# Normalisation, router and residual-seed stretch between the output projection and the expert loop: half-row u2 hand-off, new PSUM bank assignment, earlier seeding of the output accumulators

A Trainium2 kernel in raw Bass, reviewed for correctness before it was run.

## The reference

~~~python
import math
import jax, jax.numpy as jnp
from jax import lax
import numpy as np
D_MODEL = 1024
BATCH = 1
SEQ = 256
DEPTH = 1
POOL_WINDOWS = (2, 4, 8, 16)
POOL_WIDTH = D_MODEL // 2
POOL_GROUP = POOL_WIDTH // len(POOL_WINDOWS)
HEAD_DIM = 64
ATTN_GROUPS = ((128, 1), (512, 4), (2048, 16))
HEADS_PER_GROUP = 4
N_HEADS = HEADS_PER_GROUP * len(ATTN_GROUPS)
ATTN_WIDTH = N_HEADS * HEAD_DIM
ATTN_OUT_WIDTH = HEADS_PER_GROUP * HEAD_DIM
ATTN_BLOCK = 128
ROT_DIM = HEAD_DIM // 4
ROPE_THETA = 500000.0
N_BRANCHES = 2
IN_WIDTH = POOL_WIDTH + 3 * ATTN_WIDTH + N_BRANCHES * D_MODEL
N_EXPERTS = 32
TOP_K = 4
D_EXPERT = D_MODEL
SWIGLU_ALPHA = 1.702
SWIGLU_LIMIT = 7.0
MOE_BLOCK = 256
DN_ALPHA = (2.0 * DEPTH) ** 0.25
DN_BETA = (8.0 * DEPTH) ** -0.25
LN_EPS = 1e-5
NEG_INF = -1e30
kernel_name = "hybrid_pool_dilated_attn_moe_deepnorm_adaln"
def layer_norm(x, g=None, b=None):
    xf = x.astype(jnp.float32)
    mu = jnp.mean(xf, axis=-1, keepdims=True)
    var = jnp.mean(jnp.square(xf - mu), axis=-1, keepdims=True)
    y = (xf - mu) * lax.rsqrt(var + LN_EPS)
    if g is not None:
        y = y * g.astype(jnp.float32) + b.astype(jnp.float32)
    return y.astype(x.dtype)
def pool_mixer(xp, pool_w, pool_scale):
    B, S, _ = xp.shape
    G = len(POOL_WINDOWS)
    xf = xp.reshape(B, S, G, POOL_GROUP).astype(jnp.float32)
    cs = jnp.cumsum(xf, axis=1)
    cs0 = jnp.concatenate([jnp.zeros_like(cs[:, :1]), cs], axis=1)
    t = jnp.arange(S)
    means = []
    for g, w in enumerate(POOL_WINDOWS):
        c_g = cs0[:, :, g]
        lo = jnp.concatenate([jnp.zeros((B, w - 1, POOL_GROUP), jnp.float32),
                              c_g[:, :S - w + 1]], axis=1)
        cnt = jnp.minimum(t + 1, w).astype(jnp.float32)[None, :, None]
        means.append((c_g[:, 1:] - lo) / cnt)
    mixed = (jnp.stack(means, axis=2) - xf).astype(xp.dtype)
    y = jnp.einsum('bsgc,gcd->bsgd', mixed, pool_w).reshape(B, S, POOL_WIDTH)
    return y * pool_scale
def partial_rotary(x, positions):
    half = ROT_DIM // 2
    inv_freq = jnp.power(ROPE_THETA, -jnp.arange(half, dtype=jnp.float32) * (2.0 / ROT_DIM))
    ang = positions.astype(jnp.float32)[..., None] * inv_freq
    cos = jnp.cos(ang)[:, :, None, :]
    sin = jnp.sin(ang)[:, :, None, :]
    xf = x.astype(jnp.float32)
    x1, x2 = xf[..., :half], xf[..., half:ROT_DIM]
    out = jnp.concatenate([x1 * cos - x2 * sin, x2 * cos + x1 * sin, xf[..., ROT_DIM:]], axis=-1)
    return out.astype(x.dtype)
def dilated_window_attention(q, k, v, window, dilation):
    B, S, H, E = q.shape
    n_back = window // dilation
    L = S // dilation
    nb = -(-L // ATTN_BLOCK)
    Lp = nb * ATTN_BLOCK
    def to_blocks(a):
        a = a.reshape(B, L, dilation, H, E).transpose(0, 2, 1, 3, 4)
        a = jnp.pad(a, ((0, 0), (0, 0), (0, Lp - L), (0, 0), (0, 0)))
        return a.reshape(B, dilation, nb, ATTN_BLOCK, H, E)
    def with_prev(a):
        prev = jnp.pad(a[:, :, :-1], ((0, 0), (0, 0), (1, 0), (0, 0), (0, 0), (0, 0)))
        return jnp.concatenate([prev, a], axis=3)
    qb = to_blocks(q)
    kk = with_prev(to_blocks(k))
    vv = with_prev(to_blocks(v))
    s = jnp.einsum('bdnqhe,bdnkhe->bdnhqk', qb, kk,
                   preferred_element_type=jnp.float32) * (E ** -0.5)
    qi = jnp.arange(ATTN_BLOCK)[:, None]
    kj = jnp.arange(2 * ATTN_BLOCK)[None, :]
    dist = ATTN_BLOCK + qi - kj
    band = (dist >= 0) & (dist <= n_back)
    has_prev = (jnp.arange(nb)[:, None, None] > 0) | (kj[None] >= ATTN_BLOCK)
    mask = band[None] & has_prev
    s = jnp.where(mask[None, None, :, None], s, NEG_INF)
    m = jnp.max(s, axis=-1, keepdims=True)
    p = jnp.exp(s - m)
    den = jnp.sum(p, axis=-1, keepdims=True)
    o = jnp.einsum('bdnhqk,bdnkhe->bdnqhe', p.astype(v.dtype), vv,
                   preferred_element_type=jnp.float32)
    o = o / jnp.swapaxes(den, 3, 4)
    lse = jnp.swapaxes((m + jnp.log(den))[..., 0], 3, 4)
    o = o.reshape(B, dilation, Lp, H, E)[:, :, :L].transpose(0, 2, 1, 3, 4).reshape(B, S, H, E)
    lse = lse.reshape(B, dilation, Lp, H)[:, :, :L].transpose(0, 2, 1, 3).reshape(B, S, H)
    return o, lse
def clamped_swiglu_expert(xb, wg, bg, wu, bu, wd, bd):
    g = xb @ wg + bg
    up = xb @ wu + bu
    g = jnp.minimum(g, SWIGLU_LIMIT)
    up = jnp.clip(up, -SWIGLU_LIMIT, SWIGLU_LIMIT)
    h = g * jax.nn.sigmoid(SWIGLU_ALPHA * g) * (up + 1.0)
    return h @ wd + bd
def moe_ffn(u, w_router, b_router, w_gate, b_gate, w_up, b_up, w_down, b_down):
    B, S, D = u.shape
    N = B * S
    A = N * TOP_K
    xt = u.reshape(N, D)
    logits = (xt @ w_router).astype(jnp.float32) + b_router.astype(jnp.float32)
    top_val, top_idx = lax.top_k(logits, TOP_K)
    probs = jax.nn.softmax(top_val, axis=-1)
    eid = top_idx.reshape(A).astype(jnp.int32)
    tid = jnp.arange(A, dtype=jnp.int32) // TOP_K
    wgt = probs.reshape(A)
    order = jnp.argsort(eid)
    se = eid[order]
    counts = jax.ops.segment_sum(jnp.ones((A,), jnp.int32), eid, num_segments=N_EXPERTS)
    offsets = jnp.cumsum(counts) - counts
    padded = (counts + MOE_BLOCK - 1) // MOE_BLOCK * MOE_BLOCK
    pad_ends = jnp.cumsum(padded)
    pad_offsets = pad_ends - padded
    dest = pad_offsets[se] + jnp.arange(A, dtype=jnp.int32) - offsets[se]
    nblk = -(-A // MOE_BLOCK) + N_EXPERTS
    P = nblk * MOE_BLOCK
    row_tok = jnp.full((P,), N, jnp.int32).at[dest].set(tid[order])
    row_w = jnp.zeros((P,), jnp.float32).at[dest].set(wgt[order])
    blk_exp = jnp.minimum(jnp.searchsorted(pad_ends, jnp.arange(nblk) * MOE_BLOCK, side='right'),
                          N_EXPERTS - 1).astype(jnp.int32)
    xpad = jnp.concatenate([xt, jnp.zeros((1, D), xt.dtype)], axis=0)
    xs = xpad[row_tok].reshape(nblk, MOE_BLOCK, D)
    def expert_block(args):
        xb, e = args
        return clamped_swiglu_expert(xb, w_gate[e], b_gate[e], w_up[e], b_up[e], w_down[e], b_down[e])
    ys = lax.map(expert_block, (xs, blk_exp)).reshape(P, D)
    out = jax.ops.segment_sum(ys.astype(jnp.float32) * row_w[:, None], row_tok,
                              num_segments=N + 1)[:N]
    return out.astype(u.dtype).reshape(B, S, D)
def setup_inputs(seed: int = 0) -> dict:
    key = jax.random.key(seed)
    ks = jax.random.split(key, 26)
    nrm = lambda k, shape, s: jax.random.normal(k, shape, jnp.float32) * s
    Dd, L = D_MODEL, DEPTH
    G = len(POOL_WINDOWS)
    x = jax.random.normal(ks[0], (BATCH, SEQ, Dd), jnp.float32)
    c = jax.random.normal(ks[1], (BATCH, Dd), jnp.float32)
    offs = jax.random.randint(ks[2], (BATCH, 1), 0, 4096, jnp.int32)
    positions = (jnp.arange(SEQ, dtype=jnp.int32)[None, :] + offs).astype(jnp.int32)
    return {
        "x": x,
        "c": c,
        "positions": positions,
        "w_ada": nrm(ks[3], (L, Dd, 6 * Dd), 0.1 * Dd ** -0.5),
        "b_ada": nrm(ks[4], (L, 6 * Dd), 0.01),
        "w_in": nrm(ks[5], (L, Dd, IN_WIDTH), Dd ** -0.5),
        "pool_w": nrm(ks[6], (L, G, POOL_GROUP, POOL_GROUP), POOL_GROUP ** -0.5),
        "pool_scale": 1.0 + nrm(ks[7], (L, POOL_WIDTH), 0.1),
        "w_pool_out": nrm(ks[8], (L, POOL_WIDTH, Dd), POOL_WIDTH ** -0.5),
        "w_attn_out": nrm(ks[9], (L, ATTN_OUT_WIDTH, Dd), ATTN_OUT_WIDTH ** -0.5),
        "w_o": nrm(ks[10], (L, Dd, Dd), DN_BETA * Dd ** -0.5),
        "ln1_g": 1.0 + nrm(ks[11], (L, Dd), 0.02),
        "ln1_b": nrm(ks[12], (L, Dd), 0.02),
        "w_router": nrm(ks[13], (L, Dd, N_EXPERTS), Dd ** -0.5),
        "b_router": nrm(ks[14], (L, N_EXPERTS), 0.01),
        "w_gate": nrm(ks[15], (L, N_EXPERTS, Dd, D_EXPERT), Dd ** -0.5),
        "b_gate": nrm(ks[16], (L, N_EXPERTS, D_EXPERT), 0.01),
        "w_up": nrm(ks[17], (L, N_EXPERTS, Dd, D_EXPERT), Dd ** -0.5),
        "b_up": nrm(ks[18], (L, N_EXPERTS, D_EXPERT), 0.01),
        "w_down": nrm(ks[19], (L, N_EXPERTS, D_EXPERT, Dd), DN_BETA * D_EXPERT ** -0.5),
        "b_down": nrm(ks[20], (L, N_EXPERTS, Dd), 0.01),
        "ln2_g": 1.0 + nrm(ks[21], (L, Dd), 0.02),
        "ln2_b": nrm(ks[22], (L, Dd), 0.02),
    }
def reference(x, c, positions, w_ada, b_ada, w_in, pool_w, pool_scale, w_pool_out, w_attn_out,
              w_o, ln1_g, ln1_b, w_router, b_router, w_gate, b_gate, w_up, b_up, w_down, b_down,
              ln2_g, ln2_b):
    B, S, D = x.shape
    splits = [POOL_WIDTH, POOL_WIDTH + ATTN_WIDTH, POOL_WIDTH + 2 * ATTN_WIDTH,
              POOL_WIDTH + 3 * ATTN_WIDTH, POOL_WIDTH + 3 * ATTN_WIDTH + D_MODEL]
    for l in range(DEPTH):
        ada = jax.nn.silu(c) @ w_ada[l] + b_ada[l]
        shift1, scale1, gate1, shift2, scale2, gate2 = jnp.split(ada[:, None, :], 6, axis=-1)
        u = layer_norm(x) * (1.0 + scale1) + shift1
        proj = u @ w_in[l]
        xp, q, k, v, g_p, g_a = jnp.split(proj, splits, axis=-1)
        pool_y = pool_mixer(xp, pool_w[l], pool_scale[l])
        q = partial_rotary(q.reshape(B, S, N_HEADS, HEAD_DIM), positions)
        k = partial_rotary(k.reshape(B, S, N_HEADS, HEAD_DIM), positions)
        v = v.reshape(B, S, N_HEADS, HEAD_DIM)
        outs, lses = [], []
        for gi, (window, dilation) in enumerate(ATTN_GROUPS):
            hs = slice(gi * HEADS_PER_GROUP, (gi + 1) * HEADS_PER_GROUP)
            o, lse = dilated_window_attention(q[:, :, hs], k[:, :, hs], v[:, :, hs], window, dilation)
            outs.append(o)
            lses.append(lse)
        mix_w = jax.nn.softmax(jnp.stack(lses, axis=0), axis=0)
        attn = jnp.sum(mix_w[..., None] * jnp.stack(outs, axis=0), axis=0)
        attn = attn.reshape(B, S, ATTN_OUT_WIDTH).astype(x.dtype)
        merged = (jax.nn.sigmoid(g_p) * (pool_y @ w_pool_out[l])
                  + jax.nn.sigmoid(g_a) * (attn @ w_attn_out[l]))
        mix = merged @ w_o[l]
        x = layer_norm(DN_ALPHA * x + (1.0 + gate1) * mix, ln1_g[l], ln1_b[l])
        u2 = layer_norm(x) * (1.0 + scale2) + shift2
        ffn = moe_ffn(u2, w_router[l], b_router[l], w_gate[l], b_gate[l], w_up[l], b_up[l],
                      w_down[l], b_down[l])
        x = layer_norm(DN_ALPHA * x + (1.0 + gate2) * ffn, ln2_g[l], ln2_b[l])
    return x
_drawn_inputs = setup_inputs
def setup_inputs(seed=0):
    import zlib
    import numpy as np
    out = dict(_drawn_inputs(seed))
    spreads = {}
    factors = {'b_router': 3.385,
     'b_gate': 22.614,
     'b_up': 33.017,
     'b_down': 8.0,
     'ln2_g': 7.593,
     'ln2_b': 7.795}
    for name, (base, spread) in spreads.items():
        noise = np.random.default_rng([zlib.crc32(name.encode()), seed]).standard_normal(out[name].shape)
        drawn = base * np.exp(spread * noise) if base else spread * noise
        out[name] = __import__('jax').numpy.asarray(drawn.astype(out[name].dtype))
    for name, factor in factors.items():
        out[name] = (out[name] * factor).astype(out[name].dtype)
    return out
~~~

## The kernel before

This version passed the check below.

Parts that the change does not touch are left out, as marked.

~~~python
import math
from contextlib import ExitStack
import numpy as np
import concourse.bass as bass
from concourse import mybir
F32 = mybir.dt.float32
BF16 = mybir.dt.bfloat16
I32 = mybir.dt.int32
U32 = mybir.dt.uint32
ALU = mybir.AluOpType
ACT = mybir.ActivationFunctionType
AX = mybir.AxisListType
P = 128
D = 1024
S = 256
NT = S // P
KT = D // P
HALF = 512
POOL_WIDTH = D // 2
POOL_WINDOWS = (2, 4, 8, 16)
PG = len(POOL_WINDOWS)
HEAD_DIM = 64
GROUPS = ((128, 1), (512, 4), (2048, 16))
NG = len(GROUPS)
HEAD_SLOTS = 4
ATTN_WIDTH = NG * HEAD_SLOTS * HEAD_DIM
QT = ATTN_WIDTH // P
ROT_DIM = HEAD_DIM // 4
ROPE_THETA = 500000.0
NE = 32
TOP_K = 4
CAP = 64
CHUNKS = S // CAP - 1
SWIGLU_ALPHA = 1.702
SWIGLU_LIMIT = 7.0
DN_ALPHA = 2.0 ** 0.25
LN_EPS = 1e-5
NEG_INF = -1e30
SLOT = 4096
SLOTS = 8
FRONT_SLOTS = 6
UNITS = 6
BODY = 4
TURNS = NE // BODY
DVE_KT = 6
FRONT = [("ada", 0), ("ada", 1), ("ada", 2), ("ada", 3), ("in", 1), ("in", 2), ("in", 3), ("ada", 4),
# ... lines 47 to 49 left out
IN_COLS = [(0, 512), (512, 1024), (1024, 1536), (1536, 2048), (2048, 2560), (2560, 2816)] + \
          [(2816 + 512 * j, 3328 + 512 * j) for j in range(4)]
SLOT_OF = {u: n % FRONT_SLOTS for n, u in enumerate(FRONT)}
TURN_OF = {u: n // FRONT_SLOTS + 1 for n, u in enumerate(FRONT)}
FILLS = [sum(n % FRONT_SLOTS == s for n in range(len(FRONT))) if s < FRONT_SLOTS else 0 for s in range(SLOTS)]
RING = [6, 7, 2, 3, 4, 5, 0, 1]
C_IDENT, C_PERM, C_TRI = 0, 128, 256
C_RANKS, C_EXPERTS, C_PICK, C_RCNT = 384, 448, 480, 512
C_FREQ, C_EPS, C_DROP1, C_DROP2, C_ONE = 576, 577, 578, 579, 580
N_CONST = 581
PADDED = NE + 2
TWO_PI_PARTS = []
# ... lines 62 to 66 left out
ROUND = 1.5 * 2.0 ** 23
# ... lines 68 to 98 left out
def layer_kernel(nc, x, c, positions, w_ada, b_ada, w_in, pool_w, pool_scale, w_pool_out, w_attn_out, w_o,
# ... lines 100 to 102 left out
    with ctx:
        def sb(name, shape, dt=F32):
            return ctx.enter_context(nc.sbuf_tensor(name, shape, dt))
        def sem(name):
            return ctx.enter_context(nc.semaphore(name))
# ... lines 108 to 160 left out
        pick_rows = small[:, 86:102].bitcast(BF16)
        logits = view(attn_region, 0, 64).rearrange("p (t e) -> p t e", t=NT)
        top_v = view(attn_region, 64, 16).rearrange("p (t k) -> p t k", t=NT)
        top_i = view(attn_region, 80, 16, U32).rearrange("p (t k) -> p t k", t=NT)
# ... lines 165 to 170 left out
        chosen = view(attn_region, 520, 32, BF16).rearrange("p (t e) -> p t e", t=NT)
        b_router_sb = router_w[0:1, KT, :]
        tri_bf = view(attn_region, 584, 64, BF16)
        chosen_f = terms[:, :, 0, :]
        u2_parts = view(gate_region, 0, 3072, BF16).rearrange("p (m t n) -> p m t n", m=3, t=NT)
        y = view(gate_region, 3072, HALF)
        gate_min = view(gate_region, 3584, HALF)
        x_sel = view(feat_region, 0, 1024).rearrange("p (b k r) -> p b k r", b=2, k=KT)
        h = view(feat_region, 1024, HALF)
        h_t = view(feat_region, 1536, HALF).rearrange("p (c n) -> p c n", c=4)
        sig = view(acc_region, 0, HALF)
        up_c = view(acc_region, 512, HALF)
        scatter_t = view(ln_tok, 0, 1024).rearrange("p (b m t) -> p b m t", b=2, m=4)
        scatter = view(row_region, 0, NT * 192).rearrange("p (t r) -> p t r", t=NT)
        pick_tok = view(row_region, 384, 128, BF16).rearrange("p (b t r) -> p b t r", b=2, t=NT)
        pick_bias = view(row_region, 512, 64, BF16, parts=96).rearrange("p (b r) -> p b r", b=2)
        late_rank = view(row_region, 576, 2).rearrange("p (t r) -> p t r", t=NT)
        scaled_ident = view(row_region, 640, P)
        gate2_halves = view(row_region, 1024, HALF)
        y_late = view(ln_tok, 1024, HALF)
        ident = const[:, C_IDENT:C_IDENT + P]
        ranks = const[:, C_RANKS:C_RANKS + CAP]
        one = const[:, C_ONE:C_ONE + 1]
        eps = const[:, C_EPS:C_EPS + 1]
        bank = [ctx.enter_context(nc.psum_tensor(f"bank{b}", [P, HALF], F32)) for b in range(8)]
        T_BANKS = (4, 0, 1)
        G_BANK, U_BANK, Y_BANK, M_BANK = bank[4], bank[5], bank[6], bank[7]
        def slot(s):
            return ring[:, s * SLOT:(s + 1) * SLOT]
        def unit_view(u):
            s = slot(SLOT_OF[u])
            if u[0] in ("ada", "in"):
                n = HALF if u[0] == "ada" else IN_COLS[u[1]][1] - IN_COLS[u[1]][0]
# ... lines 204 to 307 left out
        JOB_GATES = len(jobs)
        jobs += [(("in", 6 + n // 2), n % 2) for n in range(8)]
        JOB_POOL = len(jobs)
# ... lines 311 to 316 left out
        def _(sp):
            for t in range(NT):
                sp.dma_start(x_tok[:, t, :], x[0, t * P:(t + 1) * P, :]).then_inc(ld_x[t], 16)
            sp.wait_ge(raw_cleared, 1)
            for m in range(3):
                sp.dma_start(b_ada_raw[32 * m:32 * m + 12, :],
                             b_ada[0].rearrange("(j n) -> j n", j=12)).then_inc(ld_b_ada, 16)
            def wait_used(u):
                if u[0] == "ada" and u[1] < 4:
                    sp.wait_ge(acc_read, u[1] + 1)
                elif u[0] == "ada":
                    sp.wait_ge(acc_ready, u[1] + 1)
                elif u[0] == "in":
                    sp.wait_ge(job_done, max(n for n, (v, _) in enumerate(jobs) if v == u) + 1)
                elif u[0] == "o":
                    sp.wait_ge(mix_done, 2 * NT)
                else:
                    sp.wait_ge(branch_done, KT // 2)
            for n, u in enumerate(FRONT):
                if n >= FRONT_SLOTS:
                    wait_used(FRONT[n - FRONT_SLOTS])
                sp.dma_start(unit_view(u), unit_source(u)).then_inc(slot_landed[n % FRONT_SLOTS], 16)
            last_in_slot = {n % FRONT_SLOTS: u for n, u in enumerate(FRONT)}
            for m in range(SLOTS):
                if RING[m] < FRONT_SLOTS:
                    wait_used(last_in_slot[RING[m]])
                else:
                    sp.wait_ge(attn_done, 1)
                sp.dma_start(expert_view(m), expert_source(m // UNITS, m % UNITS)) \
                  .then_inc(slot_landed[RING[m]], 16)
            sp.wait_ge(u2_ready, NT)
            for r, w in enumerate((ln2_g, ln2_b)):
                sp.dma_start(ln_rows[:, r, :], w.to_broadcast([P, D])).then_inc(ld_ln2, 16)
            with sp.Fori(0, TURNS - 1) as i:
                for r in range(BODY * UNITS):
                    sp.wait_ge(pe_unit_used, i * (BODY * UNITS) + (r + 1))
                    k = SLOTS + r
                    sp.dma_start(expert_view(k), expert_source(i * BODY + k // UNITS, k % UNITS)) \
                      .then_inc(slot_landed[RING[k % SLOTS]], 16)
            for r in range(BODY * UNITS - SLOTS):
                sp.wait_ge(pe_unit_used, (TURNS - 1) * BODY * UNITS + r + 1)
                k = SLOTS + r
                sp.dma_start(expert_view(k), expert_source((TURNS - 1) * BODY + k // UNITS, k % UNITS)) \
                  .then_inc(slot_landed[RING[k % SLOTS]], 16)
            sp.wait_ge(most_ready, 1)
            most = sp.value_load(most_i[0:1, :], min_val=0, max_val=S)
            with sp.If(most > CAP):
                with sp.Fori(0, NE) as e:
                    sp.wait_ge(ovf_pe, e * (6 * CHUNKS) + 1)
                    for k in range(UNITS):
                        sp.dma_start(expert_view(k), expert_source(e, k)).then_inc(ovf_landed, 16)
            for t in range(NT):
                for hf in range(2):
                    cols = slice(hf * HALF, (hf + 1) * HALF)
                    sp.wait_ge(out_ready, 2 * t + hf + 1)
                    sp.dma_start(out[0, t * P:(t + 1) * P, cols], x_tok[:, t, cols]).then_inc(out_written, 16)
            sp.wait_ge(out_written, 16 * 2 * NT)
        @block.scalar
        def _(act):
            act.dma_start(c_col, c[0].rearrange("(k p) -> p k", p=P), allow_slow_non_contiguous=True).then_inc(ld_c, 16)
            act.dma_start(const[:, :], const_table).then_inc(ld_const, 16)
            act.wait_ge(ld_c, 16)
            nc.scalar.activation(c_sig, c_col, ACT.Sigmoid).then_inc(sig_c_ready, 1)
            act.wait_ge(ld_const, 16)
            nc.scalar.activation(one_bf, one.to_broadcast([P, 2]), ACT.Copy)
            nc.scalar.activation(pick_rows, const[:, C_PICK:C_PICK + NE], ACT.Copy).then_inc(pick_ready, 1)
            for t in range(NT):
                act.wait_ge(moments_ready, t + 1)
                nc.scalar.activation(std[:, t:t + 1], moments[:, t, 1:2], ACT.Sqrt, bias=eps).then_inc(std_ready, 1)
            act.dma_start(pos_i, positions.to_broadcast([P, S])).then_inc(ld_pos, 16)
            act.dma_start(masks, mask_table.rearrange("p (g k n) -> p g k n", g=NG, k=2)).then_inc(ld_masks, 16)
            for m in range(3):
# ... lines 389 to 391 left out
            act.dma_start(pool_scale_c, pool_scale[0].rearrange("(g d) -> d g", g=PG),
                          allow_slow_non_contiguous=True).then_inc(ld_pool, 16)
            act.dma_start(router_w[:, 0:KT, :], w_router[0].rearrange("(k p) e -> p k e", p=P)) \
               .then_inc(ld_router, 16)
            act.dma_start(b_router_sb, b_router).then_inc(ld_router, 16)
            act.wait_ge(ada_cols_ready, 1)
            act.wait_ge(xn_t_done, 1)
            for k in range(KT):
                nc.scalar.activation(u_t[:, k, :], bank[k // 2][:, (k % 2) * S:(k % 2 + 1) * S], ACT.Identity,
                                     bias=shift1[:, k:k + 1], scale=scale1[:, k:k + 1]).then_inc(u_t_ready, 1)
            def row(j):
                act.wait_ge(acc_read, j + 1)
                r = j - 4
                nc.scalar.activation(ada_rows[:, r // 2, (r % 2) * HALF:(r % 2 + 1) * HALF], bank[5][:, :],
                                     ACT.Copy, bias=0.0 if r // 2 == 1 else 1.0).then_inc(row_ready, 1)
            def job(n):
                act.wait_ge(job_done, n + 1)
                src = job_bank(n)[:, :]
                pair = src.rearrange("p (j t) -> p j t", j=2)
                if n < 6:
                    nc.scalar.activation(qk[:, 2 * n:2 * n + 2, :], pair, ACT.Copy).then_inc(job_read, 1)
                elif n < 8:
                    nc.scalar.activation(v_tok[:, n - 6, 0:HALF], src, ACT.Copy).then_inc(job_read, 1)
                elif n == 8:
                    nc.scalar.activation(v_tok[:, :, HALF:ATTN_WIDTH], pair, ACT.Copy).then_inc(job_read, 1)
                elif n < JOB_GATES:
                    j = 2 * (n - 9)
                    nc.scalar.activation(xp_t[:, j:j + 2, :], pair, ACT.Copy).then_inc(job_read, 1)
                elif n < JOB_POOL:
                    j = 2 * (n - JOB_GATES)
# ... lines 422 to 446 left out
            for s in range(HEAD_SLOTS):
# ... lines 448 to 453 left out
                for g in range(NG):
                    act.wait_ge(probs_t_done, NG * s + g + 1)
                    nc.scalar.activation(probs_t[:, g, :], bank[T_BANKS[g]][:, 0:384], ACT.Copy) \
                      .then_inc(probs_t_read, 1)
                if s >= 1:
                    row(6 + s)
                job(JOB_GATES + 2 * s + 1)
            act.wait_ge(attn_done, 1)
            nc.scalar.activation(attn_t, bank[3][:, :].rearrange("p (j t) -> p j t", j=2), ACT.Copy) \
              .then_inc(attn_t_ready, 1)
            act.wait_ge(ld_pool, 32)
# ... lines 465 to 467 left out
            row(11)
            act.wait_ge(pooled, 1)
            act.wait_ge(merged, KT // 2)
            for r, w in enumerate((ln1_g, ln1_b)):
                act.dma_start(ln_rows[:, r, :], w.to_broadcast([P, D])).then_inc(ld_ln1, 16)
            act.wait_ge(y_cleared, 1)
            for hf in range(2):
                act.dma_start(y[hf * CAP:hf * CAP + NE, :], b_down[0][:, hf * HALF:(hf + 1) * HALF]) \
                   .then_inc(ld_b_down, 16)
            def norm_std(t, k):
                act.wait_ge(moments_ready, 2 + 2 * t + k + 1)
                nc.scalar.activation(std[:, t:t + 1], moments[:, t, 1:2], ACT.Sqrt, bias=eps).then_inc(std_ready, 1)
            def u2_t_half(t, b):
                act.wait_ge(u2_t_done, 2 * t + b + 1)
                nc.scalar.activation(u_t[:, 4 * b:4 * b + 4, t * P:(t + 1) * P],
                                     bank[(6, 0)[t] + b][:, :].rearrange("p (k t) -> p k t", k=4),
                                     ACT.Copy).then_inc(u2_t_ready, 1)
            def part(t, m):
                if m > 0:
                    act.wait_ge(rest_ready, 2 * t + m)
                nc.scalar.activation(u2_parts[:, m, t, :], u2[:, t, :], ACT.Copy).then_inc(part_ready, 1)
            def top_exp(t):
                act.wait_ge(top_ready, t + 1)
                nc.scalar.activation(top_e[:, t, :], top_v[:, t, 0:TOP_K], ACT.Exp, bias=top_n[:, t:t + 1],
                                     accum_out=top_s[:, t:t + 1]).then_inc(top_exp_ready, 1)
            norm_std(0, 0)
            norm_std(0, 1)
            norm_std(1, 0)
            act.wait_ge(mix_done, 2 * NT)
            for b in range(2):
                u2_t_half(0, b)
            part(0, 0)
            norm_std(1, 1)
            nc.scalar.activation(tri_bf, const[:, C_TRI:C_TRI + P], ACT.Copy).then_inc(tri_ready, 1)
            nc.scalar.activation(scaled_ident, ident, ACT.Copy, scale=DN_ALPHA).then_inc(scaled_ready, 1)
            part(0, 1)
            for b in range(2):
                u2_t_half(1, b)
            top_exp(0)
            part(1, 0)
            part(0, 2)
            act.wait_ge(u2_ready, NT)
            for hf in range(2):
                last = nc.scalar.activation(gate2_halves[hf * CAP:(hf + 1) * CAP, :],
                                            ada_rows[hf * CAP:(hf + 1) * CAP, 3, hf * HALF:(hf + 1) * HALF], ACT.Copy)
            last.then_inc(gate2_ready, 1)
            top_exp(1)
            part(1, 1)
            part(1, 2)
            act.wait_ge(weight_t_done, 1)
            act.wait_ge(scatter_t_cleared, 1)
            for hf in range(2):
                rows = slice(hf * CAP, hf * CAP + NE)
                last = nc.scalar.activation(scatter_t[rows, 1, hf:4:2, :],
                                            U_BANK[rows, 0:S].rearrange("p (t n) -> p t n", t=NT), ACT.Copy)
            last.then_inc(weight_t_ready, 1)
            act.wait_ge(gather_done, 1)
            nc.scalar.activation(x_sel[:, 0], M_BANK[:, :].rearrange("p (k r) -> p k r", k=KT), ACT.Copy) \
              .then_inc(misc_read, 1)
            with act.Fori(0, TURNS) as i:
                for j in range(BODY):
                    act.wait_ge(gather_done, i * BODY + (j + 2))
                    nc.scalar.activation(x_sel[:, (j + 1) % 2], M_BANK[:, :].rearrange("p (k r) -> p k r", k=KT),
                                         ACT.Copy).then_inc(misc_read, 1)
                    act.wait_ge(scatter_t_done, i * BODY + (j + 1))
                    nc.scalar.activation(scatter_t[:, j % 2], M_BANK[:, :].rearrange("p (m t) -> p m t", m=4),
                                         ACT.Copy).then_inc(misc_read, 1)
                    act.wait_ge(gate_min_ready, i * BODY + (j + 1))
                    nc.scalar.activation(sig, gate_min, ACT.Sigmoid, scale=SWIGLU_ALPHA).then_inc(sig_ready, 1)
                    act.wait_ge(h_t_done, i * BODY + (j + 1))
                    nc.scalar.activation(h_t, M_BANK[:, :].rearrange("p (c n) -> p c n", c=4), ACT.Copy) \
# ... lines 539 to 541 left out
            with act.If(most > CAP):
                with act.Fori(0, NE) as e:
                    for n in range(CHUNKS):
                        act.wait_ge(ovf_pe, e * (6 * CHUNKS) + (6 * n + 2))
                        nc.scalar.activation(x_sel[:, 0], M_BANK[:, :].rearrange("p (k r) -> p k r", k=KT),
                                             ACT.Copy).then_inc(ovf_act, 1)
                        act.wait_ge(ovf_pe, e * (6 * CHUNKS) + (6 * n + 3))
                        nc.scalar.activation(scatter_t[:, 0], M_BANK[:, :].rearrange("p (m t) -> p m t", m=4),
                                             ACT.Copy).then_inc(ovf_act, 1)
                        act.wait_ge(ovf_dve, e * (4 * CHUNKS) + (4 * n + 2))
                        nc.scalar.activation(sig, gate_min, ACT.Sigmoid, scale=SWIGLU_ALPHA).then_inc(ovf_act, 1)
                        act.wait_ge(ovf_pe, e * (6 * CHUNKS) + (6 * n + 5))
                        nc.scalar.activation(h_t, M_BANK[:, :].rearrange("p (c n) -> p c n", c=4), ACT.Copy) \
# ... lines 555 to 559 left out
        def _(dve):
            counts = {}
            def step(ins, s=dve_chain):
                counts[s.name] = counts.get(s.name, 0) + 1
                ins.then_inc(s, 1)
                dve.wait_ge(s, counts[s.name])
            def split(raw, parts):
                step(nc.vector.tensor_copy(parts, raw))
                for drop in (C_DROP1, C_DROP2):
                    step(nc.vector.scalar_tensor_tensor(out=raw, in0=parts, scalar=const[0:96, drop:drop + 1],
                                                        in1=raw, op0=ALU.mult, op1=ALU.add))
                    step(nc.vector.tensor_copy(parts, raw), parts_ready if drop == C_DROP2 else dve_chain)
            dve.wait_ge(sig_c_ready, 1)
            step(nc.vector.tensor_tensor(c_silu, c_col, c_sig, ALU.mult), silu_ready)
            def norm(src, dst, t, n_std):
                for hf in range(2):
                    step(nc.vector.bn_stats(stats[:, t, hf, :], src[:, t, hf * HALF:(hf + 1) * HALF]))
                step(nc.vector.bn_aggr(moments[:, t, :], stats[:, t]), moments_ready)
                dve.wait_ge(std_ready, n_std)
                step(nc.vector.reciprocal(rstd[:, t:t + 1], std[:, t:t + 1]))
                return nc.vector.tensor_scalar(dst[:, t, :], src[:, t, :], moments[:, t, 0:1], rstd[:, t:t + 1],
                                               ALU.subtract, ALU.mult)
            def scaled_norm(src, dst, t, n_std, scale_row, shift_row, s=dve_chain):
                step(nc.vector.bn_aggr(moments[:, t, :], stats[:, t]), moments_ready)
                step(nc.vector.scalar_tensor_tensor(out=dst[:, t, :], in0=src[:, t, :], scalar=moments[:, t, 0:1],
                                                    in1=scale_row, op0=ALU.subtract, op1=ALU.mult))
                dve.wait_ge(std_ready, n_std)
                step(nc.vector.reciprocal(rstd[:, t:t + 1], std[:, t:t + 1]))
                step(nc.vector.scalar_tensor_tensor(out=dst[:, t, :], in0=dst[:, t, :], scalar=rstd[:, t:t + 1],
                                                    in1=shift_row, op0=ALU.mult, op1=ALU.add), s)
            for t in range(NT):
                dve.wait_ge(ld_x[t], 16)
                norm(x_tok, xn, t, t + 1).then_inc(xn_ready, 1)
            def ada(j):
                if j >= 2:
                    dve.wait_ge(acc_read, j - 1)
                landed(dve, ("ada", j))
                w, acc = unit_view(("ada", j)), ada_acc[:, j % 2, :]
                step(nc.vector.tensor_scalar(acc, w[:, 0, :], c_silu[:, 0:1], None, ALU.mult))
                tiles = DVE_KT if j < 4 else KT
                for k in range(1, tiles):
                    ins = nc.vector.scalar_tensor_tensor(out=acc, in0=w[:, k, :], scalar=c_silu[:, k:k + 1],
                                                         in1=acc, op0=ALU.mult, op1=ALU.add)
                    if k < tiles - 1:
                        step(ins)
# ... lines 605 to 611 left out
            for q in range(4):
                nc.vector.tensor_copy(shift1[:, q:8:4], bank[4 + q][:, 0:2])
                last = nc.vector.tensor_scalar(scale1[:, q:8:4], bank[4 + q][:, 2:4], 1.0, None, ALU.add)
            last.then_inc(ada_cols_ready, 1)
            dve.wait_ge(ld_pos, 16)
# ... lines 617 to 678 left out
            for n in range(KT // 2):
# ... lines 680 to 684 left out
                step(nc.vector.tensor_tensor(ga, ga, ba, ALU.mult))
                step(nc.vector.tensor_tensor(gp, gp, ga, ALU.add), merged)
            dve.wait_ge(row_ready, 8)
            for t in range(NT):
                for hf in range(2):
                    cols = slice(hf * HALF, (hf + 1) * HALF)
                    dve.wait_ge(mix_done, 2 * t + hf + 1)
                    step(nc.vector.tensor_tensor(xn[:, t, cols], bank[2 + 2 * t + hf][:, :], ada_rows[:, 0, cols],
                                                 ALU.mult))
                    step(nc.vector.scalar_tensor_tensor(out=x_tok[:, t, cols], in0=x_tok[:, t, cols],
                                                        scalar=DN_ALPHA, in1=xn[:, t, cols],
                                                        op0=ALU.mult, op1=ALU.add))
                    step(nc.vector.bn_stats(stats[:, t, hf, :], x_tok[:, t, cols]))
                dve.wait_ge(ld_ln1, 32)
                scaled_norm(x_tok, x_tok, t, 2 + 2 * t + 1, ln_rows[:, 0, :], ln_rows[:, 1, :])
                for hf in range(2):
                    step(nc.vector.bn_stats(stats[:, t, hf, :], x_tok[:, t, hf * HALF:(hf + 1) * HALF]))
                scaled_norm(x_tok, u2, t, 2 + 2 * t + 2, ada_rows[:, 2, :], ada_rows[:, 1, :], u2_ready)
            step(nc.vector.memset(weight[:, :, NE:PADDED], 0.0), moe_chain)
            step(nc.vector.memset(rank1[:, :, NE:PADDED], 0.0), moe_chain)
            for t in range(NT):
                dve.wait_ge(logits_done, t + 1)
                step(nc.vector.tensor_copy(logits[:, t, :], bank[2 + t][:, 0:NE]), moe_chain)
                step(nc.vector.max(top_v[:, t, :], logits[:, t, :]), moe_chain)
                step(nc.vector.tensor_scalar(top_n[:, t:t + 1], top_v[:, t, 0:1], -1.0, None, ALU.mult), top_ready)
                step(nc.vector.max_index(top_i[:, t, :], top_v[:, t, :], logits[:, t, :]), moe_chain)
                step(nc.vector.tensor_copy(top_f[:, t, :], top_i[:, t, :]), moe_chain)
                dve.wait_ge(top_exp_ready, t + 1)
                step(nc.vector.reciprocal(top_r[:, t:t + 1], top_s[:, t:t + 1]), moe_chain)
                step(nc.vector.tensor_scalar(top_e[:, t, :], top_e[:, t, :], top_r[:, t:t + 1], None, ALU.mult),
                     moe_chain)
                for k in range(TOP_K):
                    ins = nc.vector.tensor_scalar(terms[:, t, k, :], const[:, C_EXPERTS:C_EXPERTS + NE],
                                                  top_f[:, t, k:k + 1], top_e[:, t, k:k + 1],
                                                  ALU.is_equal, ALU.mult)
                step(ins, moe_chain)
                step(nc.vector.tensor_reduce(weight[:, t, 0:NE], terms[:, t].rearrange("p k e -> p e k"),
                                             AX.X, ALU.add), moe_chain)
            step(nc.vector.tensor_scalar(chosen, weight[:, :, 0:NE], 0.0, None, ALU.is_gt), weight_ready)
            step(nc.vector.tensor_scalar(chosen_f, weight[:, :, 0:NE], 0.0, None, ALU.is_gt), moe_chain)
            dve.wait_ge(rank_done, 1)
            step(nc.vector.scalar_tensor_tensor(out=rank1[:, :, 0:NE],
                                                in0=Y_BANK[:, 0:NT * NE].rearrange("p (t e) -> p t e", t=NT),
                                                scalar=1.0, in1=chosen_f, op0=ALU.add, op1=ALU.mult), moe_chain)
            def pick_expert(e, b):
                col = rank1[:, :, bass.ds(e, 1)].to_broadcast([P, NT, CAP])
                return nc.vector.tensor_tensor(pick_tok[:, b], ranks.unsqueeze(1).to_broadcast([P, NT, CAP]),
                                               col, ALU.is_equal)
            def pick_biases(e, b):
# ... lines 734 to 741 left out
            nc.vector.tensor_tensor(scatter[:, :, 64:128], scatter[:, :, 64:128],
                                    weight[:, :, 0:1].to_broadcast([P, NT, CAP]), ALU.mult).then_inc(scatter_ready, 1)
            step(nc.vector.tensor_reduce(most_f, rank1[:, :, 0:NE], AX.XY, ALU.max), most_f_ready)
            dve.wait_ge(gate2_ready, 1)
            base = counts[moe_chain.name]
            own = 3
            with dve.Fori(0, TURNS) as i:
                for j in range(BODY):
                    def chain(ins, k):
                        ins.then_inc(moe_chain, 1)
                        dve.wait_ge(moe_chain, i * (BODY * own) + (base + j * own + k + 1))
                    dve.wait_ge(gate_done, i * BODY + (j + 1))
                    nc.vector.tensor_scalar(gate_min, G_BANK[:, :], SWIGLU_LIMIT, None, ALU.min) \
# ... lines 755 to 814 left out
            for t in range(NT):
                dve.wait_ge(combined, t + 1)
                for hf in range(2):
                    final(nc.vector.bn_stats(stats[:, t, hf, :], bank[2 * t + hf][:, :]))
                nc.vector.bn_aggr(moments[:, t, :], stats[:, t]).then_inc(final_moments, 1)
                dve.wait_ge(final_moments, t + 1)
                for hf in range(2):
# ... lines 822 to 827 left out
                for hf in range(2):
                    cols = slice(hf * HALF, (hf + 1) * HALF)
                    nc.vector.scalar_tensor_tensor(out=x_tok[:, t, cols], in0=x_tok[:, t, cols],
                                                   scalar=rstd[:, t:t + 1], in1=ln_rows[:, 1, cols],
                                                   op0=ALU.mult, op1=ALU.add).then_inc(out_ready, 1)
        @block.gpsimd
        def _(pool):
# ... lines 835 to 857 left out
            nc.gpsimd.memset(y, 0.0).then_inc(y_cleared, 1)
            pool.wait_ge(moments_ready, 2 + 2 * NT - 1)
            nc.gpsimd.memset(scatter, 0.0).then_inc(moe_cleared, 1)
            for t in range(NT):
# ... lines 862 to 877 left out
        def _(pe):
# ... lines 879 to 904 left out
            def row(j):
# ... lines 906 to 910 left out
                nc.tensor.matmul(bank[5][:, :], pick_rows[0:96, j:j + 1].to_broadcast([96, P]), ada_parts[:, :],
                                 start=False, stop=True).then_inc(acc_read, 1)
            def job(n):
                u, part = jobs[n]
# ... lines 915 to 933 left out
            def partner(n):
# ... lines 935 to 937 left out
                nc.tensor.matmul(bank[2 + n % 2][:, :], const[:, C_PERM:C_PERM + P],
                                 qk[:, 2 * n:2 * n + 2, :].rearrange("p j t -> p (j t)"),
                                 start=True, stop=True).then_inc(partner_done, 1)
            job(0)
            for n in range(1, 7):
# ... lines 943 to 988 left out
            for n in range(2):
                pe.wait_ge(job_read, JOB_POOL + n - 1)
                for q in range(2):
                    g = 2 * n + q
                    last = nc.tensor.matmul(job_bank(JOB_POOL + n)[:, q * S:(q + 1) * S], pool_w_sb[:, g, :],
                                            mixed[:, g, :], start=True, stop=True)
                last.then_inc(job_done, 1)
            row(10)
            row(11)
            pe.wait_ge(job_read, JOB_POOL + 2)
            pe.wait_ge(attn_t_ready, 1)
            wp, wa = unit_view(("pool_out", 0)), unit_view(("attn_out", 0))
            landed(pe, ("attn_out", 0))
            landed(pe, ("pool_out", 0))
            for n in range(KT // 2):
                if n >= 2:
                    pe.wait_ge(merged, n - 1)
                for w, src, kk, b in ((wp, xp_t, 4, 6), (wa, attn_t, 2, 0)):
                    for q in range(2):
                        f = 2 * n + q
                        for k in range(kk):
                            last = nc.tensor.matmul(bank[b + n % 2][:, q * S:(q + 1) * S],
                                                    w[:, k, f * P:(f + 1) * P], src[:, k, :],
                                                    start=k == 0, stop=k == kk - 1)
                last.then_inc(branch_done, 1)
            pe.wait_ge(row_ready, 8)
            pe.wait_ge(merged, KT // 2)
            for t in range(NT):
                for hf in range(2):
                    for k in range(KT):
                        u = ("o", k // 4)
                        if t == 0 and hf == 0 and k % 4 == 0:
                            landed(pe, u)
                        last = nc.tensor.matmul(bank[2 + 2 * t + hf][:, :], gates[:, k, t * P:(t + 1) * P],
                                                unit_view(u)[:, k % 4, hf * HALF:(hf + 1) * HALF],
                                                start=k == 0, stop=k == KT - 1)
                    last.then_inc(mix_done, 1)
            pe.wait_ge(ld_router, 32)
            for t in range(NT):
                pe.wait_ge(u2_ready, t + 1)
                for k in range(KT):
                    last = nc.tensor.transpose(bank[(6, 0)[t] + k // 4][:, (k % 4) * P:(k % 4 + 1) * P],
                                               u2[:, t, k * P:(k + 1) * P], ident)
                    if k % 4 == 3:
                        last.then_inc(u2_t_done, 1)
                for k in range(KT):
                    if k % 4 == 0:
                        pe.wait_ge(u2_t_ready, 2 * t + k // 4 + 1)
                    nc.tensor.matmul(bank[2 + t][:, 0:NE], u_t[:, k, t * P:(t + 1) * P], router_w[:, k, :],
                                     start=k == 0, stop=False)
                nc.tensor.matmul(bank[2 + t][:, 0:NE], one[0:1, :].to_broadcast([1, P]), b_router_sb,
                                 start=False, stop=True).then_inc(logits_done, 1)
            pe.wait_ge(scaled_ready, 1)
            pe.wait_ge(top_ready, NT)
            for t in range(NT):
                for hf in range(2):
                    nc.tensor.matmul(bank[2 * t + hf][:, :], scaled_ident, x_tok[:, t, hf * HALF:(hf + 1) * HALF],
                                     start=True, stop=False)
            pe.wait_ge(weight_ready, 1)
            pe.wait_ge(tri_ready, 1)
            nc.tensor.matmul(Y_BANK[:, 0:NE], tri_bf, chosen[:, 0, :], start=True, stop=True)
            nc.tensor.matmul(Y_BANK[:, NE:2 * NE], one_bf[:, 0:1].to_broadcast([P, P]), chosen[:, 0, :],
                             start=True, stop=False)
            nc.tensor.matmul(Y_BANK[:, NE:2 * NE], tri_bf, chosen[:, 1, :], start=False, stop=True) \
              .then_inc(rank_done, 1)
            for t in range(NT):
                for hf in range(2):
                    last = nc.tensor.matmul(U_BANK[hf * CAP:hf * CAP + NE, t * P:(t + 1) * P],
                                            weight[:, t, 0:NE], ident, start=True, stop=True)
            last.then_inc(weight_t_done, 1)
            def gather(b):
                for k in range(KT):
                    for t in range(NT):
# ... lines 1062 to 1066 left out
            def transpose_scatter():
# ... lines 1068 to 1073 left out
                return last
            def stream(dst, lhs, w, k0, first, last_one):
                for k in range(4):
                    for hf in range(2):
# ... lines 1078 to 1080 left out
                return last
            def add_bias(dst, b, which):
                for hf in range(2):
                    last = nc.tensor.matmul(dst[hf * CAP:(hf + 1) * CAP, :], pick_bias[:, b, :],
# ... lines 1085 to 1173 left out
            for t in range(NT):
                combine(t, (NE - 1) % 2, y, True).then_inc(combined, 1)
INPUTS = ["x", "c", "positions", "w_ada", "b_ada", "w_in", "pool_w", "pool_scale", "w_pool_out", "w_attn_out",
          "w_o", "ln1_g", "ln1_b", "w_router", "b_router", "w_gate", "b_gate", "w_up", "b_up", "w_down", "b_down",
          "ln2_g", "ln2_b"]
def kernel(**inputs):
# ... lines 1180 to 1185 left out
    aps = [nc.dram_tensor(name, a.shape, mybir.dt.from_np(a.dtype), kind="ExternalInput").ap()
           for name, a in arrays.items()]
    out = nc.dram_tensor("out", (1, S, D), F32, kind="ExternalOutput").ap()
# ... lines 1189 to 1192 left out
~~~

## The change

The change shortens the serial stretch between the attention output projection and the expert loop. The last pass of `scaled_norm` works in half rows, so statistics follow each half at once and the tensor engine can transpose the first half of `u2` while the second is still being computed. The transposes of both token tiles share banks 6 and 7 and the router logits move to banks 4 and 5, which frees banks 0 to 3. The scaled residual can then be seeded into those banks early, between transposes and router matmuls, using a scaled identity that now lives in `acc_region` and is built before the norms.

~~~diff
--- before.py
+++ after.py
@@ -184,9 +184,9 @@
         scatter = view(row_region, 0, NT * 192).rearrange("p (t r) -> p t r", t=NT)
         pick_tok = view(row_region, 384, 128, BF16).rearrange("p (b t r) -> p b t r", b=2, t=NT)
         pick_bias = view(row_region, 512, 64, BF16, parts=96).rearrange("p (b r) -> p b r", b=2)
         late_rank = view(row_region, 576, 2).rearrange("p (t r) -> p t r", t=NT)
-        scaled_ident = view(row_region, 640, P)
+        scaled_ident = view(acc_region, 0, P)
         gate2_halves = view(row_region, 1024, HALF)
         y_late = view(ln_tok, 1024, HALF)
         ident = const[:, C_IDENT:C_IDENT + P]
         ranks = const[:, C_RANKS:C_RANKS + CAP]
@@ -343,9 +343,9 @@
                 else:
                     sp.wait_ge(attn_done, 1)
                 sp.dma_start(expert_view(m), expert_source(m // UNITS, m % UNITS)) \
                   .then_inc(slot_landed[RING[m]], 16)
-            sp.wait_ge(u2_ready, NT)
+            sp.wait_ge(u2_ready, 2 * NT)
             for r, w in enumerate((ln2_g, ln2_b)):
                 sp.dma_start(ln_rows[:, r, :], w.to_broadcast([P, D])).then_inc(ld_ln2, 16)
             with sp.Fori(0, TURNS - 1) as i:
                 for r in range(BODY * UNITS):
@@ -479,9 +479,9 @@
                 nc.scalar.activation(std[:, t:t + 1], moments[:, t, 1:2], ACT.Sqrt, bias=eps).then_inc(std_ready, 1)
             def u2_t_half(t, b):
                 act.wait_ge(u2_t_done, 2 * t + b + 1)
                 nc.scalar.activation(u_t[:, 4 * b:4 * b + 4, t * P:(t + 1) * P],
-                                     bank[(6, 0)[t] + b][:, :].rearrange("p (k t) -> p k t", k=4),
+                                     bank[6 + b][:, :].rearrange("p (k t) -> p k t", k=4),
                                      ACT.Copy).then_inc(u2_t_ready, 1)
             def part(t, m):
                 if m > 0:
                     act.wait_ge(rest_ready, 2 * t + m)
@@ -489,8 +489,9 @@
             def top_exp(t):
                 act.wait_ge(top_ready, t + 1)
                 nc.scalar.activation(top_e[:, t, :], top_v[:, t, 0:TOP_K], ACT.Exp, bias=top_n[:, t:t + 1],
                                      accum_out=top_s[:, t:t + 1]).then_inc(top_exp_ready, 1)
+            nc.scalar.activation(scaled_ident, ident, ACT.Copy, scale=DN_ALPHA).then_inc(scaled_ready, 1)
             norm_std(0, 0)
             norm_std(0, 1)
             norm_std(1, 0)
             act.wait_ge(mix_done, 2 * NT)
@@ -498,16 +499,15 @@
                 u2_t_half(0, b)
             part(0, 0)
             norm_std(1, 1)
             nc.scalar.activation(tri_bf, const[:, C_TRI:C_TRI + P], ACT.Copy).then_inc(tri_ready, 1)
-            nc.scalar.activation(scaled_ident, ident, ACT.Copy, scale=DN_ALPHA).then_inc(scaled_ready, 1)
             part(0, 1)
             for b in range(2):
                 u2_t_half(1, b)
             top_exp(0)
             part(1, 0)
             part(0, 2)
-            act.wait_ge(u2_ready, NT)
+            act.wait_ge(u2_ready, 2 * NT)
             for hf in range(2):
                 last = nc.scalar.activation(gate2_halves[hf * CAP:(hf + 1) * CAP, :],
                                             ada_rows[hf * CAP:(hf + 1) * CAP, 3, hf * HALF:(hf + 1) * HALF], ACT.Copy)
             last.then_inc(gate2_ready, 1)
@@ -584,10 +584,15 @@
                 step(nc.vector.scalar_tensor_tensor(out=dst[:, t, :], in0=src[:, t, :], scalar=moments[:, t, 0:1],
                                                     in1=scale_row, op0=ALU.subtract, op1=ALU.mult))
                 dve.wait_ge(std_ready, n_std)
                 step(nc.vector.reciprocal(rstd[:, t:t + 1], std[:, t:t + 1]))
-                step(nc.vector.scalar_tensor_tensor(out=dst[:, t, :], in0=dst[:, t, :], scalar=rstd[:, t:t + 1],
-                                                    in1=shift_row, op0=ALU.mult, op1=ALU.add), s)
+                for hf in range(2):
+                    cols = slice(hf * HALF, (hf + 1) * HALF)
+                    step(nc.vector.scalar_tensor_tensor(out=dst[:, t, cols], in0=dst[:, t, cols],
+                                                        scalar=rstd[:, t:t + 1], in1=shift_row[:, cols],
+                                                        op0=ALU.mult, op1=ALU.add), s)
+                    if s is dve_chain:
+                        step(nc.vector.bn_stats(stats[:, t, hf, :], dst[:, t, cols]))
             for t in range(NT):
                 dve.wait_ge(ld_x[t], 16)
                 norm(x_tok, xn, t, t + 1).then_inc(xn_ready, 1)
             def ada(j):
@@ -696,16 +701,14 @@
                                                         op0=ALU.mult, op1=ALU.add))
                     step(nc.vector.bn_stats(stats[:, t, hf, :], x_tok[:, t, cols]))
                 dve.wait_ge(ld_ln1, 32)
                 scaled_norm(x_tok, x_tok, t, 2 + 2 * t + 1, ln_rows[:, 0, :], ln_rows[:, 1, :])
-                for hf in range(2):
-                    step(nc.vector.bn_stats(stats[:, t, hf, :], x_tok[:, t, hf * HALF:(hf + 1) * HALF]))
                 scaled_norm(x_tok, u2, t, 2 + 2 * t + 2, ada_rows[:, 2, :], ada_rows[:, 1, :], u2_ready)
             step(nc.vector.memset(weight[:, :, NE:PADDED], 0.0), moe_chain)
             step(nc.vector.memset(rank1[:, :, NE:PADDED], 0.0), moe_chain)
             for t in range(NT):
                 dve.wait_ge(logits_done, t + 1)
-                step(nc.vector.tensor_copy(logits[:, t, :], bank[2 + t][:, 0:NE]), moe_chain)
+                step(nc.vector.tensor_copy(logits[:, t, :], bank[4 + t][:, 0:NE]), moe_chain)
                 step(nc.vector.max(top_v[:, t, :], logits[:, t, :]), moe_chain)
                 step(nc.vector.tensor_scalar(top_n[:, t:t + 1], top_v[:, t, 0:1], -1.0, None, ALU.mult), top_ready)
                 step(nc.vector.max_index(top_i[:, t, :], top_v[:, t, :], logits[:, t, :]), moe_chain)
                 step(nc.vector.tensor_copy(top_f[:, t, :], top_i[:, t, :]), moe_chain)
@@ -1010,8 +1013,12 @@
                             last = nc.tensor.matmul(bank[b + n % 2][:, q * S:(q + 1) * S],
                                                     w[:, k, f * P:(f + 1) * P], src[:, k, :],
                                                     start=k == 0, stop=k == kk - 1)
                 last.then_inc(branch_done, 1)
+            def seed(t):
+                for hf in range(2):
+                    nc.tensor.matmul(bank[2 * t + hf][:, :], scaled_ident, x_tok[:, t, hf * HALF:(hf + 1) * HALF],
+                                     start=True, stop=False)
             pe.wait_ge(row_ready, 8)
             pe.wait_ge(merged, KT // 2)
             for t in range(NT):
                 for hf in range(2):
@@ -1022,29 +1029,30 @@
                         last = nc.tensor.matmul(bank[2 + 2 * t + hf][:, :], gates[:, k, t * P:(t + 1) * P],
                                                 unit_view(u)[:, k % 4, hf * HALF:(hf + 1) * HALF],
                                                 start=k == 0, stop=k == KT - 1)
                     last.then_inc(mix_done, 1)
-            pe.wait_ge(ld_router, 32)
-            for t in range(NT):
-                pe.wait_ge(u2_ready, t + 1)
+            for t in range(NT):
                 for k in range(KT):
-                    last = nc.tensor.transpose(bank[(6, 0)[t] + k // 4][:, (k % 4) * P:(k % 4 + 1) * P],
+                    if k % 4 == 0:
+                        pe.wait_ge(u2_ready, 2 * t + k // 4 + 1)
+                    last = nc.tensor.transpose(bank[6 + k // 4][:, (k % 4) * P:(k % 4 + 1) * P],
                                                u2[:, t, k * P:(k + 1) * P], ident)
                     if k % 4 == 3:
                         last.then_inc(u2_t_done, 1)
+                if t == 0:
+                    pe.wait_ge(scaled_ready, 1)
+                    seed(0)
+                    pe.wait_ge(ld_router, 32)
                 for k in range(KT):
                     if k % 4 == 0:
                         pe.wait_ge(u2_t_ready, 2 * t + k // 4 + 1)
-                    nc.tensor.matmul(bank[2 + t][:, 0:NE], u_t[:, k, t * P:(t + 1) * P], router_w[:, k, :],
+                    nc.tensor.matmul(bank[4 + t][:, 0:NE], u_t[:, k, t * P:(t + 1) * P], router_w[:, k, :],
                                      start=k == 0, stop=False)
-                nc.tensor.matmul(bank[2 + t][:, 0:NE], one[0:1, :].to_broadcast([1, P]), b_router_sb,
+                nc.tensor.matmul(bank[4 + t][:, 0:NE], one[0:1, :].to_broadcast([1, P]), b_router_sb,
                                  start=False, stop=True).then_inc(logits_done, 1)
-            pe.wait_ge(scaled_ready, 1)
-            pe.wait_ge(top_ready, NT)
-            for t in range(NT):
-                for hf in range(2):
-                    nc.tensor.matmul(bank[2 * t + hf][:, :], scaled_ident, x_tok[:, t, hf * HALF:(hf + 1) * HALF],
-                                     start=True, stop=False)
+                if t == 0:
+                    pe.wait_ge(moments_ready, 2 + 2 * NT)
+                    seed(1)
             pe.wait_ge(weight_ready, 1)
             pe.wait_ge(tri_ready, 1)
             nc.tensor.matmul(Y_BANK[:, 0:NE], tri_bf, chosen[:, 0, :], start=True, stop=True)
             nc.tensor.matmul(Y_BANK[:, NE:2 * NE], one_bf[:, 0:1].to_broadcast([P, P]), chosen[:, 0, :],
~~~

## The check

The check is the build for the chip, then a run in the instruction-level simulator with its race detector on. The run must end, and the outputs must be finite and agree with the reference within bounds. The ways it can end:

A. it passes
B. a data race: two accesses to the same memory (SBUF, PSUM or DRAM) that nothing orders, a PSUM bank conflict among them
C. a semaphore race: a wait that different increments can meet, or an increment or clear that is not ordered with a wait and can change what the wait sees
D. deadlock or hang: instructions wait on each other for ever, whether the build finds the cycle, the simulator stops, or the run times out
E. NaN or inf turns up in an output or on the way
F. wrong values: finite, but they differ from the reference by more than the check allows
G. a read of memory that was never written or still holds another tile's data, or an access out of bounds
H. the build refuses the kernel: no space, an operand or instruction that the hardware rules do not allow, or a check of the builder such as low-precision accumulation
I. the chip stops the program with an error

## The review, before the run

**`scaled_ident` in `acc_region`.** The columns are also `sig`, and by its name and size the region is `ada_acc`. The last `ada_acc` reader is PE `row(11)`. ACT ran its own `row(11)`, with `act.wait_ge(acc_read, j + 1)` = 12, before the new write. ACT has also passed `pooled`, `merged` and `y_cleared`, so earlier DVE and Pool work there is ordered too. PE reads it after `scaled_ready`. The next writer is `sig`, behind `gate_min_ready`, which follows `gate_done`, which PE issues after both seeds. Safe.

**`u2_ready` counts.** DVE now increments once per half: 1, 2 for t=0 and 3, 4 for t=1. PE waits `2 * t + k // 4 + 1` at k=0 and k=4; tiles 0–3 are exactly columns 0–511. SP reloads `ln_rows` and ACT overwrites the shift row with `gate2_halves` only after `2 * NT` = 4, past the last DVE read. The omitted Pool lines could hold another `u2_ready` wait. The visible chain already covers Pool's likely work on `u2`, through `part_ready` after `u2_t_done`.

**`stats` and `moments`.** The in-place `bn_stats` overwrites `stats[:, t, hf, :]` after `bn_aggr` has completed under `step`. Each half's statistics follow that half's final write. Only the `dve_chain` call takes this path. The second `bn_aggr` rewrites `moments` after DVE waited `std_ready`, so ACT has read the old value. `moments_ready` reaches 2 + 4 = 6, which is what PE waits for.

**Banks 0 and 1, `seed(0)`.** Their last readers are the branch merges; PE waited `merged` at `KT // 2`. Tile 0 of `x_tok` is final before `u2_ready` 1.

**Banks 2 and 3, `seed(1)`.** DVE reads them in the t=0 mix, before `u2_ready` 1. `x_tok[:, 1]` is final before the bn_aggr that brings `moments_ready` to 6; DVE then only reads it. Nothing shown writes banks 0–3 between the seeds and `combine`, so the open accumulation groups keep their written bits.

**Banks 4 and 5, logits.** This needs the most care, because DVE still reads bank 4 for the t=1 mix while PE works on t=0. Before its first write to bank 4, PE waits `u2_t_ready` 1. ACT gives that only after `norm_std(1, 0)`, which waits `moments_ready` 5. DVE issues the fifth after both t=1 reads of banks 4 and 5. The order is indirect but complete. The later `G_BANK` and `U_BANK` writes follow `weight_ready`, after both logits copies, so the dropped `top_ready` wait is not missed.

**Banks 6 and 7, transposes.** The t=1 transposes reuse them after the t=0 logits waited `u2_t_ready` 2, so ACT has read both. `Y_BANK` and `M_BANK` come after `u2_t_ready` 4. ACT reads `bank[6 + b]`, matching the writer.

**Deadlock.** PE's `scaled_ready` wait, now earlier, is met by ACT before any norm. `moments_ready` 6 needs only the third ACT norm. The final t=1 `u2` needs `norm_std(1, 1)`, behind ACT's t=0 transpose copies, which need `u2_ready` 2, not 3 or 4. ACT's `top_exp(0)` needs the t=0 logits, which PE issues before `seed(1)`. `u2_t_half(1, b)` needs `u2_ready` 3 and 4, after `norm_std(1, 1)`. No cycle.

**Shapes and numerics.** `shift_row[:, cols]` slices a two-dimensional row to match `dst[:, t, cols]`. The elementwise arithmetic, the seed operands and the order of the logits accumulation are unchanged. The seeds and logits stay in fp32, each 512 columns or fewer within one bank. No new uninitialised read appears.

**Least trust.** The bank 4 reuse, because its only protection is the position of `norm_std(1, 0)` in ACT's program. Next is any omitted line using `u2_ready` or `acc_region`.

A 0.87, B 0.05, C 0.01, D 0.02, E 0.01, F 0.02, G 0.01, H 0.01, I 0.00

Forecast: A

## The result

The version passed the check.

## Which parts matter

Each of these was run through the same check:

- the change without its part at lines 188 to 347 (from `scaled_ident = view(row_region, 640, P)`) of the kernel before: failed with a data race ("RaceCondition: Single-core race (core 0) / READ(row_region) without proper synchronization with prior op WRITE(row_region) which is Activation instruction #86, but this READ is only synchronized with Activation instructions through #81. / Prior Instruction I-536 : ACT Activation out=[dt.float32@row_region_set+640:[[4096, 128], [1, 128]]] in=[dt.float32@const_set:[[581, 128], [1, 128]], 0, 1.189207115002721, 0] func=ActivationFunctionType.Copy  update:S[scaled_ready]++1")
- the change without its part at lines 502 to 509 (from `nc.scalar.activation(scaled_ident, ident, ACT.Copy, scale=DN_ALPHA).th`) of the kernel before: failed with a data race ("RaceCondition: Single-core race (core 0) / WRITE(acc_region) without proper synchronization with prior op READ(acc_region) which is PE instruction #568, but this WRITE is only synchronized with PE instructions through #566. / Prior Instruction I-2459 :  PE Matmult out=[dt.float32@bank1_set:[[512, 128], [1, 512]]] in=[dt.float32@x_tok_set+512:[[2048, 128], [1, 512]], dt.float32@acc_region_set:[[1024, 128], [1, 128]]] start_tensor_calc=True stop_tensor_calc=False tile_size=(128, 128) tile_position=(0, 0) ")
- the change without its part at lines 1026 to 1046 (from `pe.wait_ge(ld_router, 32)`) of the kernel before: failed with a data race ("RaceCondition: Single-core race (core 0) / READ(ln_tok) without proper synchronization with prior op WRITE(ln_tok) which is DVE instruction #226, but this READ is only synchronized with DVE instructions through #225. / Prior Instruction I-1211 : DVE TensorScalarPtr wait:S[u2_ready]>=1 out=[dt.float32@ln_tok_set+512:[[2048, 128], [1, 512]]] in=[dt.float32@ln_tok_set+512:[[2048, 128], [1, 512]], dt.float32@small_set+70:[[104, 128], [1, 1]], dt.float32@row_region_set+1536:[[4096, 128], [1, 512]]] op0=AluOpType.mult reverse0=False op1=AluOpType.add reverse1=")

## Why

The pass rests on four orderings. Runs with a part left out tested two of them, plus the moved identity write; the others are traced from the code.

**The identity needed a new home.** ACT now builds `scaled_ident` before `norm_std(0, 0)`, with no wait on the DVE mix loop's use of `ada_rows[:, 0, cols]`. The third run's message puts `ada_rows[:, 1]` columns 512 to 1023 at `row_region_set+1536`. So `ada_rows` row 0, gate1, fills columns 0 to 1023, and the old place at column 640 lies in gate1's second half. Without the part at lines 188 to 347, the detector reports a READ of `row_region` against ACT's write at `row_region_set+640`. The reader is not printed; the mix loop's gate1 read is the one that fits. That run also kept SP's old `u2_ready` wait of 2; the message does not concern it. In `acc_region`, the next writer shown is `sig`. It follows `gate_min_ready`, hence `gate_done`, which PE issues after both seeds.

**It must be written once.** Without the part at lines 502 to 509, the old activation stays as a second write. The reported prior read has `bank1` as output and `x_tok_set+512` as input. With `2 * t + hf` = 1 and offset `t * 1024 + hf * 512` = 512, this is `seed(0)` at hf = 1. ACT's old place is ordered by `u2_t_done`, which PE raises before that seed, so the rewrite can land while PE reads. That run also kept ACT's old `u2_ready` wait of 2; the message does not concern it.

**Half-row counts.** `u2_ready` now rises twice per token tile. PE waits `2 * t + k // 4 + 1`: 1 and 2 for t = 0, 3 and 4 for t = 1. The run that kept the whole old PE block at lines 1026 to 1046 waited `t + 1`. At t = 0 that is 1, which covers only columns 0 to 511. Its message names the DVE write at `ln_tok_set+512`, the second half of tile 0. The waits `2 * NT` in SP and ACT follow the same rule. A wait of 2 in SP would release the `ln_rows` reload while DVE still works on t = 1 (alone: not run). ACT's `gate2_halves` write also stands behind `u2_t_half(1, 1)`, which needs `u2_ready` 4 through PE, so its own wait is not its only cover.

**Bank 4 and 5 for the logits.** DVE reads both in the t = 1 mix. The fifth `moments_ready` comes after those reads. ACT waits for 5 in `norm_std(1, 0)`, then copies in `u2_t_half`, and PE waits `u2_t_ready` 1 before writing bank 4. Moving `norm_std(1, 0)` below the copies would remove this cover (not run).

**Open accumulators in banks 0 to 3.** `seed(0)` runs after `merged` at `KT // 2` and after `u2_ready` 2, when `x_tok[:, 0]` is final. `seed(1)` waits `moments_ready` 2 + 2 * 2 = 6, the aggregate after the last half of `x_tok[:, 1]`; 5 would come before that affine step. Both seeds leave `stop=False`. The Trainium skill's PSUM page says a first matmul of a group clears the written bits of its whole bank on the partition quadrants it writes. A t = 1 transpose left in banks 0 and 1, or t = 1 logits left in bank 3, would therefore spoil a seed (not run). All `u2` transposes now use banks 6 and 7. PE rewrites them for t = 1 only after waiting `u2_t_ready` 2.

The statistics stay right because `bn_stats` for each half follows that half's write under `step`. The dropped `top_ready` wait guarded logits in banks 2 and 3, which now hold none.

No run isolates the bank moves, the `moments_ready` wait or the half-wise statistics. Each failing run shows only its first race. The lines left out, including earlier users of `acc_region`, are covered only by the pass itself.

## On a chip

The speed this reordering aims at is not measured by anything shown. The seeds held open through later work rely on written bits; the Trainium skill's PSUM page measures that rule on trn2, and the code gives each seed `start=True`, but no run of this kernel on a chip is shown.

## The review in hindsight

The forecast was right. The deciding step was counting across three engines for bank 4: `u2_t_ready` 1 comes from ACT only after `norm_std(1, 0)`, which needs `moments_ready` 5, issued after DVE's t = 1 reads. The count of `u2_ready` as 1, 2 and 3, 4 was also exact, and the run with the old PE block failed just there.

One gap is real though harmless. The review checked that `scaled_ident` is safe in `acc_region` but did not ask why it had to leave `row_region`. The run without the move shows that the earlier write would have hit live data at column 640; the mix loop's `ada_rows[:, 0, cols]` read points to gate1. The statement that `row(11)` holds the last `ada_acc` reader was inferred in part from names and sizes, and the printed lines do not show it in full. The place it trusted least, bank 4, was sound, and no run with a part left out tested it.

## What to carry to other kernels

When a producer starts to signal per half instead of per tile, recount every wait on that semaphore, on every engine; one consumer left at the old count can be a race. When a write moves earlier in an engine's program, check what its buffer still holds at the new moment, and make sure the old write is gone. When accumulators are seeded early, check that no other accumulation group starts in their banks before the last add.
